# A change to a kernel

A Trainium2 kernel in Tile for eight cores. Each change is traced through the code before it is run; then its result is given, and at the end why.

## The inputs

From the reference program:

~~~python
D_MODEL = 1024
BATCH = 1
SEQ = 1024
DEPTH = 1
CTX_LEN = 256
GRID_W = 64
HG_DK = 128
HG_DV = 128
HG_HEADS = (D_MODEL // 2) // HG_DV
ML_DK = 128
ML_DV = 128
ML_HEADS = (D_MODEL // 2) // ML_DV
HG_KW = HG_HEADS * HG_DK
HG_VW = HG_HEADS * HG_DV
ML_KW = ML_HEADS * ML_DK
ML_VW = ML_HEADS * ML_DV
MIX_WIDTH = HG_VW + ML_VW
HG_CHUNK = 32
ML_CHUNK = 64
CONV_K = 3
N_EXPERTS = 16
EC_CAPACITY = 2
EXPERT_FF = 1024
NORM_EPS = 1e-6
HG_Q = 0
HG_I = HG_Q + HG_KW
HG_G = HG_I + HG_VW
HG_FF = HG_G + HG_VW
ML_Q = HG_FF + 2 * HG_KW
ML_V = ML_Q + 2 * ML_KW
ML_O = ML_V + ML_VW
ML_GATES = ML_O + ML_VW
PROJ_OUT = ML_GATES + 4 * ML_HEADS
kernel_name = "hgrn2_mlstm_ec_moe_diffusion_block"
_drawn_inputs = setup_float32
def setup_float32(seed: int = 0) -> dict:
    key = jax.random.key(0)
    ks = jax.random.split(key, 24)
    f32 = jnp.float32
    nrm = lambda k, shape, s: s * jax.random.normal(k, shape, f32)
    D = D_MODEL
    gate_base = jnp.stack([jnp.zeros((ML_HEADS,), f32), jnp.linspace(3.0, 6.0, ML_HEADS, dtype=f32)])
    ml_gate_b = (jnp.broadcast_to(gate_base, (DEPTH, 2, 2, ML_HEADS)) + nrm(ks[10], (DEPTH, 2, 2, ML_HEADS), 0.1)).reshape(DEPTH, 4 * ML_HEADS)
    return {
        "x": nrm(ks[0], (BATCH, SEQ, D), 1.0),
        "c": nrm(ks[1], (BATCH, D), 1.0),
        "ctx": nrm(ks[2], (BATCH, CTX_LEN, D), 1.0),
        "c_ctx": nrm(ks[3], (D,), 1.0),
        "ada_w": nrm(ks[4], (DEPTH, D, 6 * D), 0.5 * D ** -0.5),
        "ada_b": nrm(ks[5], (DEPTH, 6 * D), 0.02),
        "norm1_w": 1.0 + nrm(ks[6], (DEPTH, D), 0.02),
        "w_in": nrm(ks[7], (DEPTH, D, PROJ_OUT), D ** -0.5),
        "conv_w": nrm(ks[8], (DEPTH, CONV_K, CONV_K, 2 * ML_KW), 1.0 / CONV_K),
        "conv_b": nrm(ks[9], (DEPTH, 2 * ML_KW), 0.02),
        "hg_lb_logits": nrm(ks[11], (DEPTH + 1, 2, HG_KW), 0.5),
        "ml_gate_b": ml_gate_b,
        "hg_norm_w": 1.0 + nrm(ks[12], (DEPTH, HG_VW), 0.02),
        "ml_norm_w": 1.0 + nrm(ks[13], (DEPTH, ML_VW), 0.02),
        "w_out": nrm(ks[14], (DEPTH, MIX_WIDTH, D), MIX_WIDTH ** -0.5),
        "norm2_w": 1.0 + nrm(ks[15], (DEPTH, D), 0.02),
        "router_w": nrm(ks[16], (DEPTH, D, N_EXPERTS), D ** -0.5),
        "exp_w_gate": nrm(ks[17], (DEPTH, N_EXPERTS, D, EXPERT_FF), D ** -0.5),
        "exp_w_up": nrm(ks[18], (DEPTH, N_EXPERTS, D, EXPERT_FF), D ** -0.5),
        "exp_w_down": nrm(ks[19], (DEPTH, N_EXPERTS, EXPERT_FF, D), EXPERT_FF ** -0.5),
        "final_norm_w": 1.0 + nrm(ks[20], (D,), 0.02),
    }
def setup_float32(seed=0):
    import zlib
    import numpy as np
    out = dict(_drawn_inputs(seed))
    spreads = {}
    factors = {'ctx': 4.72,
     'c_ctx': 4.098,
     'ada_b': 3.038,
     'norm1_w': 8.0,
     'conv_b': 64.0,
     'hg_lb_logits': 8.0,
     'hg_norm_w': 8.0,
     'ml_norm_w': 64.0,
     'norm2_w': 8.0,
     'final_norm_w': 8.555,
     'conv_w': 3.255}
    for name, (base, spread) in spreads.items():
        noise = np.random.default_rng([zlib.crc32(name.encode()), seed]).standard_normal(out[name].shape)
        drawn = base * np.exp(spread * noise) if base else spread * noise
        out[name] = __import__('jax').numpy.asarray(drawn.astype(out[name].dtype))
    for name, factor in factors.items():
        out[name] = (out[name] * factor).astype(out[name].dtype)
    return out
def setup_inputs():
    return {k: jnp.asarray(v).astype(jnp.bfloat16) for k, v in setup_float32(0).items()}
~~~

## The kernel

This version passes the check below. Parts that the changes do not touch are left out, as marked.

~~~python
import math
import concourse.bass as bass
from concourse import mybir
from concourse.kernels.custom_comms.mesh import (
    tile_mesh_allgather_device,
    tile_mesh_alltoall_device,
)
from concourse.libnrt import PhysicalAddress
from concourse.replica_groups import get_dma_mask_from_physical, logical_to_physical_core_id
G = [list(range(8))]
AF = mybir.ActivationFunctionType
ALU = mybir.AluOpType
BF = mybir.dt.bfloat16
F32 = mybir.dt.float32
I32 = mybir.dt.int32
U16 = mybir.dt.uint16
HF = mybir.dt.float16
AX = mybir.AxisListType
LN_S = math.log(128.0 ** -0.5 * 0.25)
EPS = 1e-6
def input_shard_spec():
    e = (None, ("core_a", "core_b", "hbm"), None, None)
    return {"exp_w_gate": e, "exp_w_up": e, "exp_w_down": e}
def kernel(tc, ins, outs):
    nc = tc.nc
    V, S, T, P, Y = nc.vector, nc.scalar, nc.tensor, nc.gpsimd, nc.sync
# ... lines 27 to 35 left out
    ):
        def ps(name, shape=(128, 512), dt=F32):
            return psp.tile(list(shape), dt, name=name, tag="ps")
        def psl(name, shape=(128, 512), dt=F32):
            return plp.tile(list(shape), dt, name=name, tag="pl")
        def ld(out, in_):
            tc.keep_in_program_order(Y.dma_start(out=out, in_=in_))
        def pin(i_):
            tc.keep_in_program_order(i_)
        est = tc.sbuf_pool(name="s1", bufs=1)
        s1 = est.__enter__()
        esc = tc.sbuf_pool(name="scr", bufs=3)
        scr = esc.__enter__()
        ifr = cst.tile([128, 128], F32, name="ifr")
        jfr = cst.tile([128, 128], F32, name="jfr")
        iint = s1.tile([128, 128], I32, name="iint")
        jint = s1.tile([128, 128], I32, name="jint")
        P.iota(iint[:], [[1, 128]], base=0, channel_multiplier=0)
        P.iota(jint[:], [[0, 128]], base=0, channel_multiplier=1)
        V.tensor_copy(ifr[:], iint[:])
        V.tensor_copy(jfr[:], jint[:])
        idf = cst.tile([128, 128], F32, name="idf")
        V.tensor_tensor(out=idf[:], in0=ifr[:], in1=jfr[:], op=ALU.is_equal)
        ij = cst.tile([128, 2, 128], BF, name="ij")
        V.tensor_copy(ij[:, 0, :], idf[:])
        idb = ij[:, 0, :]
        revb = ij[:, 1, :]
        idhc = cst.tile([128, 128], HF, name="idhc")
        idh = idhc[:]
        tmpc = s1.tile([128, 128], F32, name="tmpc")
        V.tensor_tensor(out=tmpc[:], in0=ifr[:], in1=jfr[:], op=ALU.add)
        V.tensor_scalar(out=revb, in0=tmpc[:], scalar1=127.0, scalar2=None, op0=ALU.is_equal)
        perm = s1.tile([128, 128], BF, name="perm")
        V.tensor_copy(perm[:], ij[:, bass.ds(dirn, 1), :].rearrange("p o n -> p (o n)"))
        neg = cst.tile([128, 8], F32, name="neg")
        V.memset(neg[:], -0.5)
        vT = cst.tile([128, 128], F32, name="vT")
        m1g = cst.tile([128, 8, 6], F32, name="m1g")
        scb = cst.tile([128, 8, 2], HF, name="scb")
        def start_modulation():
            vps = ps("vps", (128, 16), BF)
            T.transpose(vps[:], rowsA[:], idb[0:16, 0:16])
            cth = cst.tile([128, 16], F32, name="cth")
# ... lines 79 to 88 left out
        rowsA = cst.tile([16, 128], BF, name="rowsA")
        rowsB = cst.tile([58, 128], BF, name="rowsB")
        rowsC = cst.tile([36, 128], BF, name="rowsC")
        ld(out=rowsA[0:8, :], in_=ins["c"][0, :].rearrange("(r p) -> r p", p=128))
        ld(out=rowsA[8:16, :], in_=ins["c_ctx"][:].rearrange("(r p) -> r p", p=128))
        ada1 = s1.tile([128, 8, 256], BF, name="ada1")
# ... lines 95 to 98 left out
        xs = sx.tile([128, 10, 1024], BF, name="xs", offset=0)
        def load_block(s):
            if s < 2:
                blk = dirn * (1 - 2 * s) + s
                src = ins["ctx"][0, bass.ds(blk * 128, 128), :]
            else:
                c = s - 2
                blk = dirn * (7 - 2 * c) + c
                src = ins["x"][0, bass.ds(blk * 128, 128), :]
            ld(out=xs[:, s, :], in_=src)
        kT = sa.tile([128, 9, 128], HF, name="kT")
        sb = sa.tile([128, 8, 128], BF, name="sb")
        pm = sa.tile([128, 10, 128], HF, name="pm")
# ... lines 112 to 122 left out
        m1s = cst.tile([128, 6], F32, name="m1s")
        gate1 = cst.tile([128, 6], F32, name="gate1")
        ss = s1.tile([128, 2, 2], F32, name="ss")
# ... lines 126 to 131 left out
        V.tensor_tensor(out=ss[:, 0, :], in0=ss[:, 0, :], in1=ss[:, 1, :], op=ALU.add)
        V.tensor_scalar(out=ss[:, 0, :], in0=ss[:, 0, :], scalar1=1.0 / 1024, scalar2=EPS, op0=ALU.mult, op1=ALU.add)
        P.tensor_tensor(out=m1s[:, 4:6], in0=ss[:, 0, :], in1=neg[:, 0:2], op=ALU.pow)
# ... lines 135 to 138 left out
        wt = sa.tile([128, 8, 912], BF, name="wt")
        win = ins["w_in"][0].rearrange("(k p) n -> p k n", p=128)
        CQ, CF, CMQ, CMK, CI, CMV, CG, CGO = 0, 128, 256, 384, 512, 640, 768, 784
# ... lines 142 to 157 left out
        gbias = s1.tile([128, 16], BF, name="gbias")
        ld(out=gbias[:], in_=ins["ml_gate_b"][0, :].partition_broadcast(128))
        ada2 = sa.tile([128, 8, 512], BF, name="ada2")
        ld(out=ada2[:], in_=ins["ada_w"][0, :, bass.ds(pid * 512 + 2048, 512)].rearrange("(k p) n -> p k n", p=128))
        m2s = cst.tile([128, 4], F32, name="m2s")
# ... lines 163 to 166 left out
        acol = cst.tile([128, 2, 8], F32, name="acol")
        bcol = cst.tile([128, 2, 8], F32, name="bcol")
# ... lines 169 to 178 left out
                c = s - 2
                rs = m1g[:, bass.ds(dirn * (7 - 2 * c) + c, 1), 4:5]
            V.tensor_scalar(out=pm[:, s, :], in0=perm[:], scalar1=rs.rearrange("p a b -> p (a b)"), scalar2=None, op0=ALU.mult)
        u = sa.tile([128, 8, 1280], HF, name="u")
        n_ev = 0
        for (g0, g1) in ((0, 2), (2, 6), (6, 10)):
            v = 1 if g0 == 0 else 0
            w = (g1 - g0) * 128
            for k in range(8):
                tp = ps("tp")
                for s in range(g0, g1):
                    T.matmul(tp[:, (s - g0) * 128:(s - g0) * 128 + 128], lhsT=xs[:, s, k * 128:k * 128 + 128], rhs=pm[:, s, :],
                             start=True, stop=True)
                dst = u[:, k, g0 * 128:g1 * 128]
                if n_ev % 2 == 0:
                    S.activation(dst, tp[:, 0:w], AF.Identity, scale=acol[:, v, k:k + 1], bias=bcol[:, v, k:k + 1])
                else:
                    V.tensor_scalar(out=dst, in0=tp[:, 0:w], scalar1=acol[:, v, k:k + 1], scalar2=bcol[:, v, k:k + 1],
                                    op0=ALU.mult, op1=ALU.add)
                n_ev += 1
        V.tensor_copy(idhc[:], idf[:])
        tri = s1.tile([128, 128], F32, name="tri")
        V.tensor_tensor(out=tri[:], in0=ifr[:], in1=jfr[:], op=ALU.is_ge)
        onesf = cst.tile([128, 128], F32, name="onesf")
        V.memset(onesf[:], 1.0)
        onesb = s1.tile([128, 512], BF, name="onesb")
        V.memset(onesb[:], 1.0)
        bigm = s1.tile([128, 128], BF, name="bigm")
        V.tensor_scalar(out=bigm[:], in0=tri[:], scalar1=-1e30, scalar2=1e30, op0=ALU.mult, op1=ALU.add)
        xint = s1.tile([128, 128], I32, name="xint")
        V.tensor_tensor(out=xint[:], in0=iint[:], in1=jint[:], op=ALU.bitwise_xor)
        xm = s1.tile([128, 128], F32, name="xm")
        V.tensor_copy(xm[:], xint[:])
        V.tensor_tensor(out=xm[:], in0=xm[:], in1=tri[:], op=ALU.mult)
        masks = {}
        mk_ = s1.tile([128, 128], U16, name="mask0")
        V.tensor_copy(mk_[:], idf[:])
        masks[0] = mk_
        for b in (1, 2, 4, 8):
            m = s1.tile([128, 128], U16, name=f"mask{b}")
            tm = s1.tile([128, 128], F32, name=f"tmask{b}", tag="tmask")
            V.tensor_scalar(out=tm[:], in0=xm[:], scalar1=float(2 * b), scalar2=None, op0=ALU.is_lt)
            V.scalar_tensor_tensor(out=m[:], in0=xm[:], scalar=float(b), in1=tm[:], op0=ALU.is_ge, op1=ALU.mult)
            masks[b] = m
        m = s1.tile([128, 128], U16, name="mask16")
        V.tensor_scalar(out=m[:], in0=xm[:], scalar1=16.0, scalar2=None, op0=ALU.is_ge)
        masks[16] = m
        onesw = cst.tile([128, 2, 128], BF, name="onesw")
        V.memset(onesw[:, 0, :], 1.0)
        V.memset(onesw[:, 1, :], 0.5)
        sel3 = cst.tile([96, 16], BF, name="sel3")
        for i in range(3):
            V.tensor_copy(sel3[32 * i:32 * i + 32, :], idb[32 * i:32 * i + 32, 32 * i:32 * i + 16])
        rkc = cst.tile([128, 8], BF, name="rkc")
        V.memset(rkc[:], 0.0)
        V.memset(rkc[0:1, :], 192.0)
        V.memset(rkc[32:33, 5:8], -0.5)
        order_pe = [True]
        def mm(out, lhsT, rhs, start=True, stop=True):
            i_ = T.matmul(out, lhsT=lhsT, rhs=rhs, start=start, stop=stop)
            if order_pe[0]:
                pin(i_)
        def tr(out, in_, ident):
            i_ = T.transpose(out, in_, ident)
            if order_pe[0]:
                pin(i_)
        def warm(n):
            wp = ps("warm")
            for _ in range(n):
                mm(wp[:], lhsT=onesw[:, 0, :], rhs=g2b[:, 0:512])
        def proj(col, t0, t1, name):
            p_ = ps(name)
            for k in range(8):
                mm(p_[:, 0:t1 - t0], lhsT=wt[:, k, col:col + 128], rhs=u[:, k, t0:t1], start=(k == 0), stop=(k == 7))
            return p_
        lbc = cst.tile([128, 4], F32, name="lbc")
        V.tensor_tensor(out=lbc[:, 0:1], in0=vT[:, 56:57], in1=vT[:, 57:58], op=ALU.subtract)
        S.activation(lbc[:, 1:2], lbc[:, 0:1], AF.Tanh, scale=0.5)
        c2 = cst.tile([128, 4], F32, name="c2")
        V.tensor_scalar(out=c2[:, 0:1], in0=lbc[:, 1:2], scalar1=-0.25, scalar2=0.25, op0=ALU.mult, op1=ALU.add)
        V.tensor_scalar(out=c2[:, 1:2], in0=c2[:, 0:1], scalar1=-1.0, scalar2=None, op0=ALU.mult)
        V.tensor_scalar(out=c2[:, 2:3], in0=c2[:, 0:1], scalar1=-1.0, scalar2=1.0, op0=ALU.mult, op1=ALU.add)
        V.tensor_scalar(out=c2[:, 3:4], in0=c2[:, 0:1], scalar1=0.5, scalar2=None, op0=ALU.mult)
        ff = s1.tile([128, 1280], F32, name="ff")
        kt = s1.tile([128, 1280], HF, name="kt")
        for (t0, t1) in ((0, 256), (256, 768), (768, 1280)):
            zp = proj(CF, t0, t1, "zp")
            tf = scr.tile([128, 512], F32, name="tf", tag="scr")[:, 0:t1 - t0]
# ... lines 267 to 269 left out
        q2 = s1.tile([128, 1024], HF, name="q2")
        qt = s1.tile([128, 1024], HF, name="qt")
        for hf in range(2):
# ... lines 273 to 275 left out
            tq = scr.tile([128, 512], F32, name="tq", tag="scr")
# ... lines 277 to 279 left out
        ssb = s1.tile([128, 8, 128], BF, name="ssb")
        V.memset(ssb[:], 0.0)
        tots = {1: ff}
        for b in (1, 2, 4, 8, 16, 32, 64):
            tots[2 * b] = s1.tile([128, 1280 // (2 * b)], F32, name=f"tot{2 * b}")
        def evac_scores(sp, hf, b):
            V.copy_predicated(ssb[:, 4 * hf:4 * hf + 4, :], masks[b][:].unsqueeze(1).to_broadcast([128, 4, 128]),
                              sp[:].rearrange("p (c n) -> p c n", c=4))
        def decay_tree():
# ... lines 289 to 334 left out
        m2g = cst.tile([128, 8, 4], F32, name="m2g")
        fnw = cst.tile([128, 128], BF, name="fnw")
        rw = cst.tile([128, 8, 16], BF, name="rw")
        wo = wts.tile([128, 8, 1024], BF, name="wo", offset=32768)
        xo = wtb.tile([128, 1024], BF, name="xo")
        wg = wts.tile([128, 2, 8, 1024], BF, name="wg", offset=0)
        wu0 = wtb.tile([128, 8, 1024], BF, name="wu0")
# ... lines 342 to 347 left out
        gate2 = cst.tile([128, 4], F32, name="gate2")
# ... lines 349 to 357 left out
        cws = s1.tile([128, 20], F32, name="cws")
        cwt = s1.tile([128, 2, 2, 9], F32, name="cwt")
        cd = sx.tile([128, 20, 128], BF, name="cd", offset=0)
# ... lines 361 to 369 left out
        pads = [sx.tile([128, 18, 66], HF, name=f"pad{a}", offset=5120 + a * 2400) for a in range(2)]
        cpad = sx.tile([128, 258], HF, name="cpad", offset=9920)
        hv = s1.tile([128, 10, 128], HF, name="hv")
        mv = s1.tile([128, 10, 129], HF, name="mv")
        V.memset(mv[:, :, 128:129], 1.0)
        gts = s1.tile([128, 10, 16], F32, name="gts")
        sndA = s1.tile([128, 8, 128], BF, name="sndA")
        sndB = s1.tile([128, 8, 256], BF, name="sndB")
        def slot_of(c):
            return dirn * (7 - 2 * c) + c
        def token_major(s):
            n = 272 if s < 2 else 400
            vp = ps("vp")
            for k in range(8):
                mm(vp[:, 0:n], lhsT=u[:, k, s * 128:s * 128 + 128], rhs=wt[:, k, CI:CI + n], start=(k == 0), stop=(k == 7))
            S.activation(hv[:, s, :], vp[:, 0:128], AF.Copy)
            S.activation(mv[:, s, 0:128], vp[:, 128:256], AF.Copy)
            S.activation(gts[:, s, :], vp[:, 256:272], AF.Copy)
            if s >= 2:
                S.activation(sndB[:, bass.ds(slot_of(s - 2), 1), 128:256].rearrange("p o n -> p (o n)"), vp[:, 272:400], AF.Copy)
        def conv_proj(a, hf):
            kp = ps("kp")
            for k in range(8):
                mm(kp[:], lhsT=wt[:, k, (CMQ, CMK)[a]:(CMQ, CMK)[a] + 128], rhs=u[:, k, 256 + 512 * hf:768 + 512 * hf],
                   start=(k == 0), stop=(k == 7))
                if k == 3:
                    yield
            S.activation(pads[a][:, 1 + 8 * hf:9 + 8 * hf, 1:65], kp[:].rearrange("p (r c) -> p r c", c=64), AF.Copy)
            yield
# ... lines 399 to 411 left out
        gi = s1.tile([128, 10], F32, name="gi")
        gf = s1.tile([128, 10], F32, name="gf")
        gcl = dirn * 8 + head
        V.tensor_tensor(out=gts[:], in0=gts[:], in1=gbias[:].unsqueeze(1).to_broadcast([128, 10, 16]), op=ALU.add)
        V.tensor_copy(gi[:], gts[:, :, bass.ds(gcl, 1)].rearrange("p s o -> p (s o)"))
        V.tensor_copy(gf[:], gts[:, :, bass.ds(gcl + 4, 1)].rearrange("p s o -> p (s o)"))
        ga = s1.tile([128, 10], F32, name="ga")
# ... lines 419 to 421 left out
        lf = s1.tile([128, 10], F32, name="lf")
        V.scalar_tensor_tensor(out=lf[:], in0=gf[:], scalar=0.0, in1=ga[:], op0=ALU.min, op1=ALU.subtract)
        ce = s1.tile([128, 11], F32, name="ce")
        V.memset(ce[:, 0:1], 0.0)
        V.tensor_tensor_scan(out=ce[:, 1:11], data0=onesf[:, 0:10], data1=lf[:], initial=0.0, op0=ALU.mult, op1=ALU.add)
        bcum = s1.tile([128, 10], F32, name="bcum")
        gg = s1.tile([128, 10], F32, name="gg")
        gsc = s1.tile([128, 10], F32, name="gsc")
        gT = s1.tile([10, 128], F32, name="gT")
        lm = s1.tile([10, 128], F32, name="lm")
        cr = s1.tile([1, 11], F32, name="cr")
        crs = s1.tile([1, 10], F32, name="crs")
        cc = s1.tile([10, 1], F32, name="cc")
        mend = s1.tile([128, 11], F32, name="mend")
        mrow = s1.tile([10, 128], F32, name="mrow")
        mres = [tmpc[0:10, :], xm[0:10, :]]
        mr3 = xint[0:96, :].bitcast(BF)[:, 0:128]
        P.memset(mr3, 0.0)
        em = s1.tile([128, 10], F32, name="em")
        wk = s1.tile([128, 10], F32, name="wk")
        ws = s1.tile([128, 10], F32, name="ws")
        wi = s1.tile([10, 128], BF, name="wi")
        pex = pm[:].bitcast(BF).rearrange("p s n -> p (s n)")[:, 0:1024]
        def gates():
            gps = ps("gps")
            bp, gtp, crp, mcp = gps[:, 0:10], gps[0:10, 128:256], gps[0:1, 16:26], gps[:, 64:74]
            ccp, mep = gps[:, 32:48], gps[:, 48:64]
            mm(bp, lhsT=tri[:], rhs=lf[:], start=True, stop=False)
            mm(bp, lhsT=onesf[:], rhs=ce[:, 0:10], start=False, stop=True)
            V.tensor_copy(bcum[:], bp)
            V.tensor_tensor(out=gg[:], in0=gi[:], in1=bcum[:], op=ALU.subtract)
            V.tensor_scalar(out=gsc[:], in0=gg[:], scalar1=LN_S, scalar2=None, op0=ALU.add)
            yield
            tr(gtp, gg[:], idf[:])
            V.tensor_copy(gT[:], gtp)
            V.tensor_tensor_scan(out=lm[:], data0=gT[:], data1=gT[:], initial=-3e38, op0=ALU.max, op1=ALU.max)
            yield
            mm(crp, lhsT=lm[:, 127:128], rhs=idf[0:10, 0:10])
            V.memset(cr[:, 0:1], 0.0)
            V.tensor_copy(crs[:], crp)
# ... lines 462 to 467 left out
            V.tensor_scalar(out=mrow[:], in0=lm[:], scalar1=cc[:], scalar2=None, op0=ALU.max)
            V.tensor_tensor(out=wk[:], in0=gsc[:], in1=mend[:, 1:11], op=ALU.subtract)
            S.activation(wk[:], wk[:], AF.Exp)
            V.tensor_tensor(out=ws[:], in0=mend[:, 0:10], in1=mend[:, 1:11], op=ALU.subtract)
            S.activation(ws[:], ws[:], AF.Exp)
            S.activation(wi[:], mrow[:], AF.Exp, scale=-1.0, bias=cc[:])
            yield
            tr(mcp, mrow[:], idf[0:10, 0:10])
            V.tensor_copy(mr3[0:10, :], mrow[:])
            V.tensor_tensor(out=mres[0], in0=mrow[:], in1=mr3[0:10, :], op=ALU.subtract)
            V.tensor_copy(mr3[32:42, :], mres[0])
            V.tensor_copy(mres[1], mr3[32:42, :])
            V.tensor_tensor(out=mres[1], in0=mres[0], in1=mres[1], op=ALU.subtract)
            V.tensor_copy(mr3[64:74, :], mres[1])
            V.tensor_tensor(out=em[:], in0=mcp, in1=bcum[:], op=ALU.add)
            S.activation(em[:], em[:], AF.Exp, scale=-1.0)
            yield
            for hf in range(2):
                mbp = ps("mbp")
                for c in range(4 * hf, 4 * hf + 4):
                    o0 = (c % 4) * 128
                    s = c + 2
                    mm(mbp[:, o0:o0 + 128], lhsT=sel3[:, s:s + 1].to_broadcast([96, 128]), rhs=mr3, start=True, stop=False)
                    mm(mbp[:, o0:o0 + 128], lhsT=idb, rhs=bigm[:], start=False, stop=True)
                for c in range(4 * hf, 4 * hf + 4):
                    o0 = (c % 4) * 128
# ... lines 494 to 496 left out
        cfs = [s1.tile([128, 129], F32, name=f"cf{i}") for i in range(4)]
        sfs = [t_[:, 0:128] for t_ in cfs]
        rB = wtb.tile([128, 8, 256], BF, name="rB")
        def hg_states():
# ... lines 501 to 523 left out
            for hf in range(2):
                op_ = psl("hop")
                for c in range(4 * hf, 4 * hf + 4):
                    o0 = (c % 4) * 128
                    mm(op_[:, o0:o0 + 128], lhsT=ssb[:, c, :], rhs=hv[:, c + 2, :], start=True, stop=False)
                    mm(op_[:, o0:o0 + 128], lhsT=qt[:, c * 128:c * 128 + 128], rhs=sb[:, c, :], start=False, stop=True)
                for c in range(4 * hf, 4 * hf + 4):
                    o0 = (c % 4) * 128
# ... lines 532 to 535 left out
        mq = s1.tile([128, 1024], HF, name="mq")
        mk = s1.tile([128, 1280], HF, name="mk")
        mqk = [mq, mk]
        tc_ = sx.tile([128, 256], F32, name="tcv", offset=10496)
        tcs = [sx.tile([128, 512], F32, name=f"tcx{i}", offset=11520 + 2048 * i) for i in range(2)]
        def ctx_proj():
            kp = proj(CMK, 0, 256, "kp")
            S.activation(cpad[:, 1:257], kp[:, 0:256], AF.Copy)
        def ctx_conv():
            yc = ps("yc")
            for j in range(3):
                mm(yc[:, 0:256], lhsT=cd[:, 9 + 3 + j, :], rhs=cpad[:, j:j + 256], start=(j == 0), stop=False)
            mm(yc[:, 0:256], lhsT=cd[:, 19, :], rhs=onesb[:, 0:256], start=False, stop=True)
            S.activation(tc_[:, 0:256], yc[:, 0:256], AF.Tanh, scale=0.5)
            V.scalar_tensor_tensor(out=mk[:, 0:256], in0=tc_[:, 0:256], scalar=1.0, in1=yc[:, 0:256], op0=ALU.add, op1=ALU.mult)
        def conv(a, hf):
            yp = ps("yp")
            yv = yp[:].rearrange("p (r c) -> p r c", c=64)
            for t in range(9):
                i, j = t // 3, t % 3
                mm(yv, lhsT=cd[:, 9 * a + t, :], rhs=pads[a][:, 8 * hf + i:8 * hf + i + 8, j:j + 64], start=(t == 0), stop=False)
                if t == 4:
                    yield
            mm(yp[:], lhsT=cd[:, 18 + a, :], rhs=onesb[:], start=False, stop=True)
            o0 = (256 if a else 0) + 512 * hf
            S.activation(tcs[hf][:], yp[:], AF.Tanh, scale=0.5)
            V.scalar_tensor_tensor(out=mqk[a][:, o0:o0 + 512], in0=tcs[hf][:], scalar=1.0, in1=yp[:], op0=ALU.add, op1=ALU.mult)
            yield
        mkT = sx.tile([128, 9, 128], BF, name="mkT", offset=15616)
        cb = sx.tile([128, 8, 129], BF, name="cb", offset=17920)
# ... lines 566 to 594 left out
        for _ in tree:
# ... lines 596 to 599 left out
        for _ in k0:
# ... lines 601 to 614 left out
        mod2 = cst.tile([128, 32], F32, name="mod2")
        V.tensor_tensor(out=mod2[:], in0=m2g[:].rearrange("p r f -> p (r f)"), in1=vT[:, 24:56], op=ALU.add)
        a2c = cst.tile([128, 8], F32, name="a2c")
        V.scalar_tensor_tensor(out=a2c[:], in0=mod2[:, 16:24], scalar=1.0, in1=vT[:, 58:66], op0=ALU.add, op1=ALU.mult)
        b2c = mod2[:, 8:16]
        modb = cst.tile([128, 32], BF, name="modb")
        V.tensor_copy(modb[:], mod2[:])
        g1b = s1.tile([128, 1024], BF, name="g1b")
        g2b = wtb.tile([128, 1024], BF, name="g2b")
        for (dst, base) in ((g1b, 0), (g2b, 24)):
            for hf in range(2):
                gp = ps("gp")
                for k in range(4):
                    mm(gp[:, k * 128:k * 128 + 128], lhsT=modb[:, base + 4 * hf + k:base + 4 * hf + k + 1].to_broadcast([128, 128]),
                             rhs=idb, start=True, stop=True)
                S.activation(dst[:, 512 * hf:512 * hf + 512], gp[:], AF.Copy)
        nw = cst.tile([128, 8], F32, name="nw")
        V.tensor_scalar(out=nw[:, 0:4], in0=vT[:, 66:70], scalar1=0.5 * math.sqrt(128.0), scalar2=None, op0=ALU.mult)
        V.tensor_scalar(out=nw[:, 4:8], in0=vT[:, 70:74], scalar1=0.5, scalar2=None, op0=ALU.mult)
# ... lines 634 to 636 left out
        rwa = cst.tile([128, 8, 16], HF, name="rwa")
# ... lines 638 to 642 left out
        rbias = cst.tile([128, 16], F32, name="rbias")
# ... lines 644 to 665 left out
        for hf in range(2):
            mm(xps[hf][:], lhsT=idb, rhs=xo[:, 512 * hf:512 * hf + 512], start=True, stop=False)
        gA4 = ff[:, 0:512].rearrange("p (h n) -> p h n", h=4)
        gB = xo[:].bitcast(F32)
        sth = s1.tile([128, 4], F32, name="sth")
# ... lines 671 to 681 left out
        op2 = ps("op2")
        mm(op2[:].rearrange("p (h n) -> p h n", h=4), lhsT=revb, rhs=rB[:, 1::2, 128:256], start=True, stop=True)
        hgp = ps("hgp")
        h3 = hgp[:].rearrange("p (h n) -> p h n", h=4)
        mm(h3, lhsT=idb, rhs=rB[:, 0::2, 0:128], start=True, stop=False)
        mm(h3, lhsT=revb, rhs=rB[:, 1::2, 0:128], start=False, stop=True)
        for h in range(4):
            S.activation(ff[:, 512 + h * 128:640 + h * 128], h3[:, h, :], AF.Square, accum_out=sth[:, h:h + 1])
        P.tensor_scalar(out=sth[:], in0=sth[:], scalar1=128 * EPS, scalar2=None, op0=ALU.add)
        P.tensor_tensor(out=sth[:], in0=sth[:], in1=neg[:, 0:4], op=ALU.pow)
        g_in = rB[:, 0::2, 128:256]
        S.activation(gA4, g_in, AF.Tanh, scale=0.5)
        V.scalar_tensor_tensor(out=gA4, in0=gA4, scalar=1.0, in1=g_in, op0=ALU.add, op1=ALU.mult)
        S.activation(gB, op2[:], AF.Tanh, scale=0.5)
        V.tensor_scalar(out=gB, in0=gB, scalar1=1.0, scalar2=None, op0=ALU.add)
        for hf in range(2):
# ... lines 698 to 701 left out
            for c in range(4 * hf, 4 * hf + 4):
                o0 = (c % 4) * 128
                lt = pt[:, c * 128:c * 128 + 128]
                lq = wq[:, c * 128:c * 128 + 128]
                mm(nump[:, o0:o0 + 128], lhsT=lt, rhs=mv[:, c + 2, 0:128], start=True, stop=False)
                mm(nump[:, o0:o0 + 128], lhsT=lq, rhs=cb[:, c, 0:128], start=False, stop=True)
                mm(denp[:, c % 4:c % 4 + 1], lhsT=lt, rhs=mv[:, c + 2, 128:129], start=True, stop=False)
                mm(denp[:, c % 4:c % 4 + 1], lhsT=lq, rhs=cb[:, c, 128:129], start=False, stop=True)
        rden = s1.tile([128, 8], F32, name="rden")
        def inverse(hf):
            rs = rden[:, 4 * hf:4 * hf + 4]
            pin(S.activation(rs, dens[hf][:], AF.Abs))
            pin(V.tensor_tensor(out=rs, in0=rs, in1=em[:, 2 + 4 * hf:6 + 4 * hf], op=ALU.max))
            pin(V.reciprocal(rs, rs))
        def heads_out(chunks):
            for c in chunks:
                o0 = (c % 4) * 128
                pin(S.activation(sndA[:, bass.ds(slot_of(c), 1), :].rearrange("p o n -> p (o n)"), nums[c // 4][:, o0:o0 + 128], AF.Copy,
                                 scale=rden[:, c:c + 1]))
# ... lines 721 to 724 left out
        for h in range(4):
            pin(V.scalar_tensor_tensor(out=q2[:, h * 128:h * 128 + 128], in0=h3[:, h, :], scalar=sth[:, h:h + 1], in1=gA4[:, h, :],
                                   op0=ALU.mult, op1=ALU.mult))
        warm(4)
        mhp = ps("mhp", (128, 512), HF)
        for k in range(4):
            tr(mhp[:, k * 128:k * 128 + 128], q2[:, k * 128:k * 128 + 128], idh)
        for k in range(4):
            pin(S.activation(q2[:, 512 + k * 128:640 + k * 128], mhp[:, k * 128:k * 128 + 128], AF.Copy, scale=nw[:, k:k + 1]))
        warm(8)
        rA = wtb.tile([128, 8, 128], BF, name="rA")
        tile_mesh_alltoall_device(tc, rA[:], sndA[:], replica_groups=G)
# ... lines 737 to 740 left out
        with tc.tile_pool(name="dp", bufs=1, space=bass.MemoryType.DRAM) as dpool, tc.sbuf_pool(name="s2", bufs=1, reuse_waits="tile") as s2, tc.sbuf_pool(name="so", bufs=1, reuse_waits="tile") as so:
            wd = s2.tile([128, 2, 8, 1024], BF, name="wd")
            wu1 = s2.tile([128, 8, 1024], BF, name="wu1")
# ... lines 744 to 746 left out
            st = s2.tile([128, 16], F32, name="st")
            iob = s2.tile([128, 128], HF, name="iob")
            P.tensor_copy(iob[:], ifr[:])
            epsl = s2.tile([128, 2], F32, name="epsl")
            P.memset(epsl[:, 0:1], EPS)
            pin(S.activation(epsl[:, 1:2], epsl[:, 0:1], AF.Sqrt))
            bst = s2.tile([128, 4, 6], F32, name="bst")
            jk = s2.tile([128, 512], F32, name="jk")
            mlp = ps("mlp")
            m3 = mlp[:].rearrange("p (h n) -> p h n", h=4)
            mm(m3, lhsT=idb, rhs=rA[:, 0::2, :], start=True, stop=False)
            mm(m3, lhsT=revb, rhs=rA[:, 1::2, :], start=False, stop=True)
            mv4 = st[:, 0:8].rearrange("p (h t) -> p h t", t=2)
            for h in range(4):
# ... lines 761 to 764 left out
            xc = so.tile([128, 4, 128], F32, name="xc", offset=0)
            mix = so.tile([128, 512], HF, name="mix", offset=2048)
            for h in range(4):
                V.scalar_tensor_tensor(out=xc[:, h, :], in0=m3[:, h, :], scalar=mv4[:, h, 0:1], in1=gB[:, h * 128:h * 128 + 128],
                                       op0=ALU.subtract, op1=ALU.mult)
            for h in range(4):
                if h % 2 == 0:
# ... lines 772 to 774 left out
            for hf in range(2):
                for k in range(4):
                    mm(xps[hf][:], lhsT=q2[:, 512 + k * 128:640 + k * 128], rhs=woh[:, k, 512 * hf:512 * hf + 512], start=False, stop=False)
            warm(3)
            mxp = ps("mxp", (128, 512), HF)
            for k in range(4):
                tr(mxp[:, k * 128:k * 128 + 128], mix[:, k * 128:k * 128 + 128], idh)
            mixT = so.tile([128, 4, 128], HF, name="mixT", offset=3072)
# ... lines 783 to 788 left out
            x1 = s2.tile([128, 1024], HF, name="x1")
            rsx = s2.tile([128, 4], F32, name="rsx")
            x1T = so.tile([128, 8, 128], HF, name="x1T", offset=10240)
            warm(1)
            for hf in range(2):
                for k in range(4):
# ... lines 795 to 798 left out
            for hf in range(2):
# ... lines 800 to 802 left out
                V.tensor_copy(x1T[:, 4 * hf:4 * hf + 4, :], xtp[:].rearrange("p (k n) -> p k n", k=4))
            warm(1)
            pay = s2.tile([128, 17], F32, name="pay")
            V.tensor_tensor(out=rsx[:, 2:3], in0=rsx[:, 0:1], in1=rsx[:, 1:2], op=ALU.add)
# ... lines 807 to 811 left out
            for k in range(8):
                mm(lgp[:], lhsT=x1T[:, k, :], rhs=rwa[:, k, :], start=(k == 0), stop=(k == 7))
            warm(18)
            lg = s2.tile([128, 16], F32, name="lg")
            mx = s2.tile([128, 2], F32, name="mx")
            V.scalar_tensor_tensor(out=lg[:], in0=lgp[:], scalar=rsx[:, 3:4], in1=rbias[:], op0=ALU.mult, op1=ALU.subtract)
            V.tensor_reduce(out=mx[:, 0:1], in_=lg[:], axis=AX.X, op=ALU.min)
            S.activation(lg[:], lg[:], AF.Exp, scale=-1.0, bias=mx[:, 0:1], accum_out=mx[:, 1:2])
            V.reciprocal(mx[:, 1:2], mx[:, 1:2])
            V.tensor_scalar(out=pay[:, 0:16], in0=lg[:], scalar1=mx[:, 1:2], scalar2=None, op0=ALU.mult)
            x1n = s2.tile([128, 1024], HF, name="x1n")
            pin(V.tensor_scalar(out=x1n[:], in0=x1[:], scalar1=pay[:, 16:17], scalar2=None, op0=ALU.mult))
            payg = s2.tile([128, 8, 17], F32, name="payg")
            tile_mesh_allgather_device(tc, payg[:], pay[:], "R p f -> S p R f", replica_groups=G)
            gate3 = s2.tile([128, 1], F32, name="gate3")
            ld(out=gate3[:], in_=payg[:, 0, 0:1])
            def load_down(e, halves=(0, 1)):
                for hf in halves:
                    ld(out=wd[:, e, 4 * hf:4 * hf + 4, :],
                       in_=ins["exp_w_down"][0, e, 512 * hf:512 * hf + 512, :].rearrange("(k p) n -> p k n", p=128))
            load_down(0)
            x1g = wts.tile([128, 8, 1024], HF, name="x1g", offset=32768)
            tile_mesh_allgather_device(tc, x1g[:], x1n[:], "R p f -> S p R f", replica_groups=G)
            x1d = dpool.tile([1024, 1024], HF, name="x1d")
            ld(out=x1d[:, :].rearrange("(r p) n -> p r n", p=128), in_=x1g[:])
            load_down(1, (0,))
            af = s2.tile([128, 2, 8], F32, name="af")
            key = s2.tile([128, 2, 8], I32, name="key")
            kidx = s2.tile([128, 8], I32, name="kidx")
# ... lines 841 to 844 left out
            tid = s2.tile([128, 8], I32, name="tid")
            P.iota(tid[:], [[128, 8]], base=0, channel_multiplier=1)
            V.tensor_copy(af[:].rearrange("p e r -> p r e"), payg[:, :, bass.ds(pid * 2, 2)])
            afr = s2.tile([128, 2, 8, 2], HF, name="afr")
# ... lines 849 to 851 left out
            x1r = s2.tile([128, 8, 128], HF, name="x1r")
            tile_mesh_alltoall_device(tc, x1r[:], x1[:].rearrange("p (r n) -> p r n", r=8), replica_groups=G)
            k3 = s2.tile([128, 3, 32], BF, name="k3")
            kres = s2.tile([128, 2, 16], F32, name="kres")
            kfl = keyf.rearrange("p e r -> p (e r)")
            V.memset(k3[:, :, 16:32], 0.0)
            V.tensor_copy(k3[:, 0, 0:16], kfl)
            V.tensor_tensor(out=kres[:, 0, :], in0=kfl, in1=k3[:, 0, 0:16], op=ALU.subtract)
            V.tensor_copy(k3[:, 1, 0:16], kres[:, 0, :])
            V.tensor_tensor(out=k3[:, 2, 0:16], in0=kres[:, 0, :], in1=k3[:, 1, 0:16], op=ALU.subtract)
            ktp3 = ps("ktp3", (96, 128), BF)
            tr(ktp3[:], k3[:].rearrange("p i c -> p (i c)"), idb)
            kT3 = s2.tile([96, 128], BF, name="kT3")
            V.tensor_copy(kT3[:], ktp3[:])
            arow = so.tile([128, 2, 1024], F32, name="arow", offset=4096)
            cmps = [so.tile([128, 1024], BF, name=f"cmp{i}", offset=12288 + 2048 * i) for i in range(8)]
            zb = s2.tile([128, 128], BF, name="zb")
            V.memset(zb[:], 0.0)
            ohs = s2.tile([128, 2, 1024], BF, name="ohs")
            xsT = s2.tile([128, 8, 256], HF, name="xsT")
            gcol = s2.tile([128, 2], F32, name="gcol")
            yr = []
            def spread_keys(e):
                for hf in range(2):
                    ap_ = ps("arp")
                    for r in range(4):
                        c_ = 8 * e + 4 * hf + r
                        mm(ap_[:, r * 128:r * 128 + 128], lhsT=sel3[:, c_:c_ + 1].to_broadcast([96, 128]), rhs=kT3[:])
                    if hf == 0:
                        pin(V.tensor_copy(arow[:, e, 0:512], ap_[:]))
                    else:
                        pin(S.activation(arow[:, e, 512:1024], ap_[:], AF.Copy))
            rank = s2.tile([128, 2, 8], F32, name="rank")
            oht = s2.tile([128, 2, 8, 128], HF, name="oht")
            def compare(rows):
                for r in rows:
                    kc = keyf[:, 0, r:r + 1]
                    if r >= 5:
                        pin(S.activation(cmps[r][:], arow[:, 0, :], AF.Sign, scale=-1.0, bias=kc))
                    elif r == 4:
                        P.tensor_scalar(out=cmps[r][:], in0=arow[:, 0, :], scalar1=kc, scalar2=None, op0=ALU.is_lt)
                    else:
                        pin(V.tensor_scalar(out=cmps[r][:], in0=arow[:, 0, :], scalar1=kc, scalar2=None, op0=ALU.is_lt))
            def one_hot(e):
                for r in range(8):
                    pin(V.tensor_scalar(out=oht[:, e, r, :], in0=iob[:], scalar1=rank[:, e, r:r + 1], scalar2=None, op0=ALU.is_equal))
            def count():
                rkp = ps("rkp", (128, 8))
                mm(rkp[:], lhsT=onesw[:, 0, :], rhs=rkc[:], start=True, stop=False)
                for r in (0, 5, 1, 2, 6, 3, 4, 7):
                    for b in range(8):
                        mm(rkp[:, b:b + 1], lhsT=cmps[r][:, b * 128:b * 128 + 128], rhs=onesw[:, 1 if r >= 5 else 0, 0:1],
                           start=False, stop=(r == 7 and b == 7))
                    if r != 4:
                        warm(1)
                pin(V.tensor_copy(rank[:, 0, :], rkp[:]))
                one_hot(0)
            def row_ranks():
                nkey = s2.tile([128, 8], F32, name="nkey")
                pin(V.tensor_scalar(out=nkey[:], in0=keyf[:, 1, :], scalar1=-1.0, scalar2=None, op0=ALU.mult))
                for r in range(8):
                    if r >= 4:
                        pin(S.activation(cmps[r][:], arow[:, 1, :], AF.Sign, bias=nkey[:, r:r + 1], accum_out=rank[:, 1, r:r + 1]))
                    else:
                        pin(V.tensor_scalar(out=cmps[r][:], in0=arow[:, 1, :], scalar1=keyf[:, 1, r:r + 1], scalar2=0.0, op0=ALU.is_gt,
                                            op1=ALU.add, accum_out=rank[:, 1, r:r + 1]))
                pin(V.tensor_scalar(out=rank[:, 1, 4:8], in0=rank[:, 1, 4:8], scalar1=0.5, scalar2=511.5, op0=ALU.mult, op1=ALU.add))
                one_hot(1)
            def slot_major(e):
                hp = psl("hp", (128, 1024), HF)
                for r in range(8):
                    tr(hp[:, r * 128:r * 128 + 128], oht[:, e, r, :], idh)
                return hp
            def share_slots(e, hp):
                pin(S.activation(ohs[:, e, :], hp[:], AF.Copy))
                tile_mesh_allgather_device(tc, ohas[e][:], ohs[:, e, :], "R p f -> S p R f", replica_groups=G)
            def gates_of(e):
                gp = ps("gp", (128, 2))
                for r in range(8):
                    mm(gp[:], lhsT=oht[:, e, r, :], rhs=afr[:, e, r, :], start=(r == 0), stop=(r == 7))
                return gp
            def modulate(e, banks):
                for k in range(8):
                    dst = xsT[:, k, e * 128:e * 128 + 128]
                    n = 8 // len(banks)
                    src = banks[k // n][:, (k % n) * 128:(k % n) * 128 + 128]
                    if k // n % 2 == 1:
                        pin(V.tensor_scalar(out=dst, in0=src, scalar1=a2c[:, k:k + 1], scalar2=b2c[:, k:k + 1], op0=ALU.mult, op1=ALU.add))
                    else:
                        pin(S.activation(dst, src, AF.Identity, scale=a2c[:, k:k + 1], bias=b2c[:, k:k + 1]))
            def dispatch():
                dps = [ps("dp", (128, 256)) for _ in range(4)]
                for dp in dps[0:2]:
                    mm(dp[:], lhsT=zb[:], rhs=g2b[:, 0:256], start=True, stop=False)
                def spread(k, r):
                    mm(dps[k // 2][:, (k % 2) * 128:(k % 2) * 128 + 128], lhsT=x1g[:, r, k * 128:k * 128 + 128], rhs=oht[:, 0, r, :],
                       start=(k >= 4 and r == 0), stop=(r == 7 and (k >= 4 or k % 2 == 1)))
# ... lines 949 to 957 left out
            def fetch():
                gp = gates_of(1)
                row = s2.tile([128, 1], I32, name="row")
                pin(V.tensor_copy(row[:], gp[:, 1:2]))
                pin(V.tensor_scalar(out=gcol[:, 1:2], in0=gp[:, 0:1], scalar1=1.0 / 1024, scalar2=None, op0=ALU.mult))
                P.indirect_dma_start(xrow[:], None, x1d[:, :], bass.IndirectOffsetOnAxis(ap=row[:, 0:1], axis=0))
                gate4 = s2.tile([128, 1], HF, name="gate4")
                ld(out=gate4[:], in_=xrow[:, 0:1])
                load_down(1, (1,))
            def fetched():
                banks = [ps("xrp", (128, 512), HF) for _ in range(2)]
                for k in range(8):
                    tr(banks[k // 4][:, (k % 4) * 128:(k % 4) * 128 + 128], xrow[:, k * 128:k * 128 + 128], idh)
                modulate(1, banks)
            xrow = s2.tile([128, 1024], HF, name="xrow")
            hTs = [s2.tile([128, 8, 128], BF, name=f"hT{e}") for e in range(2)]
            def gate_up(e, hf):
# ... lines 975 to 984 left out
                th = s2.tile([128, 512], F32, name=f"th{hf}")
# ... lines 986 to 990 left out
            def down(e, between=None):
                got = None
                ysb = s2.tile([128, 8, 128], BF, name=f"ysb{e}")
# ... lines 994 to 1001 left out
                yrv = s2.tile([128, 8, 128], BF, name=f"yr{e}")
# ... lines 1003 to 1006 left out
            def zslice(b):
                return zps[b // 2][:, (b % 2) * 128:(b % 2) * 128 + 128]
            def combine(e, q):
                if e == 0:
                    zps.append(psl(f"zp{q}") if q < 2 else ps(f"zp{q}"))
                    mm(zps[q][:, 0:256].rearrange("p (b n) -> p b n", b=2), lhsT=idb, rhs=x1r[:, 2 * q:2 * q + 2, :],
                       start=True, stop=False)
                for b in (2 * q, 2 * q + 1):
                    for r in range(8):
                        mm(zslice(b), lhsT=ohas[e][:, r, b * 128:b * 128 + 128], rhs=yr[e][:, r, :], start=False,
                           stop=(e == 1 and r == 7 and b % 2 == 1))
            ohas = [so.tile([128, 8, 1024], BF, name=f"oha{e}", offset=16384 * e) for e in range(2)]
# ... lines 1019 to 1034 left out
            def middle():
                fetched()
                share_slots(0, hp0)
            down(0, middle)
            zg = wu0[:].rearrange("p k n -> p (k n)").bitcast(F32).rearrange("p (h r n) -> p h r n", h=4, r=8)
            sqg = s2.tile([128, 4, 8, 2], F32, name="sqg")
            P.memset(sqg[:], 0.0)
            zw = s2.tile([128, 4, 128], F32, name="zw")
            zwb = zw[:].bitcast(BF)
            sqs = s2.tile([128, 4, 2], F32, name="sqs")
# ... lines 1045 to 1052 left out
            epsc = s2.tile([128, 2], F32, name="epsc")
# ... lines 1054 to 1058 left out
            ot = wts.tile([128, 8, 1024], BF, name="ot", offset=18432)
            rf = s2.tile([128, 8], F32, name="rf")
            zgb = zg.bitcast(BF)
            def roots(q):
                rfh = rf[:, 2 * q:2 * q + 2]
                pin(V.tensor_reduce(out=rfh, in_=sqg[:, q, :, :].rearrange("p r b -> p b r"), axis=AX.X, op=ALU.add))
                pin(S.activation(rfh, rfh, AF.Sqrt, bias=epsc[:, 0:1]))
            def scale(b, eng):
                o4 = ot[:, b, :].rearrange("p (r n) -> p r n", r=8)
                src = zgb[:, b // 2, :, 128 * (b % 2):128 * (b % 2) + 128]
                if eng is S:
                    pin(S.activation(o4, src, AF.Copy, scale=rf[:, b:b + 1]))
                else:
                    pin(V.tensor_scalar(out=o4, in0=src, scalar1=rf[:, b:b + 1], scalar2=None, op0=ALU.mult))
            def columns(q):
                combine(1, q)
                pin(V.tensor_tensor(out=zwb[:, q, :].rearrange("p (b n) -> p b n", b=2),
                                    in0=zps[q][:, 0:256].rearrange("p (b n) -> p b n", b=2),
                                    in1=fnw[:].unsqueeze(1).to_broadcast([128, 2, 128]), op=ALU.mult))
                for b in range(2):
                    pin(S.activation(jk[:, 0:128], zslice(2 * q + b), AF.Square, accum_out=sqs[:, q, b:b + 1]))
# ... lines 1080 to 1118 left out
~~~

## The check

Each version is built for the chip and then run in the instruction-level simulator with its race detector on. The run must end, and the outputs must be finite and agree with the reference within bounds. A version can fail by a data race, a semaphore race, a deadlock, NaN or inf, wrong values, a read of memory that it has not written, or a refusal by the build. The simulator fills memory that was never written with NaN and refuses most reads of bytes that still belong to an earlier tile. Tile gives a tile its slot at its first write; tiles of one tag take their slots in the order in which the code first writes them, while other ready work may be reordered; a deadlock over slots is found when the kernel is built.

## Change 1, to the kernel above

~~~diff
--- before.py
+++ after.py
@@ -52,12 +52,12 @@
         jint = s1.tile([128, 128], I32, name="jint")
         P.iota(iint[:], [[1, 128]], base=0, channel_multiplier=0)
         P.iota(jint[:], [[0, 128]], base=0, channel_multiplier=1)
-        V.tensor_copy(ifr[:], iint[:])
-        V.tensor_copy(jfr[:], jint[:])
+        pin(V.tensor_copy(ifr[:], iint[:]))
+        pin(V.tensor_copy(jfr[:], jint[:]))
         idf = cst.tile([128, 128], F32, name="idf")
-        V.tensor_tensor(out=idf[:], in0=ifr[:], in1=jfr[:], op=ALU.is_equal)
+        pin(V.tensor_tensor(out=idf[:], in0=ifr[:], in1=jfr[:], op=ALU.is_equal))
         ij = cst.tile([128, 2, 128], BF, name="ij")
-        V.tensor_copy(ij[:, 0, :], idf[:])
+        pin(V.tensor_copy(ij[:, 0, :], idf[:]))
         idb = ij[:, 0, :]
         revb = ij[:, 1, :]
         idhc = cst.tile([128, 128], HF, name="idhc")
@@ -67,6 +67,8 @@
         V.tensor_scalar(out=revb, in0=tmpc[:], scalar1=127.0, scalar2=None, op0=ALU.is_equal)
         perm = s1.tile([128, 128], BF, name="perm")
         V.tensor_copy(perm[:], ij[:, bass.ds(dirn, 1), :].rearrange("p o n -> p (o n)"))
+        onesb = s1.tile([128, 512], BF, name="onesb")
+        V.memset(onesb[:], 1.0)
         neg = cst.tile([128, 8], F32, name="neg")
         V.memset(neg[:], -0.5)
         vT = cst.tile([128, 128], F32, name="vT")
@@ -179,6 +181,9 @@
                 c = s - 2
                 rs = m1g[:, bass.ds(dirn * (7 - 2 * c) + c, 1), 4:5]
             V.tensor_scalar(out=pm[:, s, :], in0=perm[:], scalar1=rs.rearrange("p a b -> p (a b)"), scalar2=None, op0=ALU.mult)
+        wp = ps("warm")
+        for _ in range(12):
+            T.matmul(wp[:], lhsT=onesb[:, 0:128], rhs=onesb[:], start=True, stop=True)
         u = sa.tile([128, 8, 1280], HF, name="u")
         n_ev = 0
         for (g0, g1) in ((0, 2), (2, 6), (6, 10)):
@@ -190,7 +195,7 @@
                     T.matmul(tp[:, (s - g0) * 128:(s - g0) * 128 + 128], lhsT=xs[:, s, k * 128:k * 128 + 128], rhs=pm[:, s, :],
                              start=True, stop=True)
                 dst = u[:, k, g0 * 128:g1 * 128]
-                if n_ev % 2 == 0:
+                if n_ev % 2 == 0 or n_ev == 5:
                     S.activation(dst, tp[:, 0:w], AF.Identity, scale=acol[:, v, k:k + 1], bias=bcol[:, v, k:k + 1])
                 else:
                     V.tensor_scalar(out=dst, in0=tp[:, 0:w], scalar1=acol[:, v, k:k + 1], scalar2=bcol[:, v, k:k + 1],
@@ -201,28 +206,25 @@
         V.tensor_tensor(out=tri[:], in0=ifr[:], in1=jfr[:], op=ALU.is_ge)
         onesf = cst.tile([128, 128], F32, name="onesf")
         V.memset(onesf[:], 1.0)
-        onesb = s1.tile([128, 512], BF, name="onesb")
-        V.memset(onesb[:], 1.0)
         bigm = s1.tile([128, 128], BF, name="bigm")
-        V.tensor_scalar(out=bigm[:], in0=tri[:], scalar1=-1e30, scalar2=1e30, op0=ALU.mult, op1=ALU.add)
+        P.tensor_scalar(out=bigm[:], in0=tri[:], scalar1=-1e30, scalar2=1e30, op0=ALU.mult, op1=ALU.add)
         xint = s1.tile([128, 128], I32, name="xint")
         V.tensor_tensor(out=xint[:], in0=iint[:], in1=jint[:], op=ALU.bitwise_xor)
         xm = s1.tile([128, 128], F32, name="xm")
-        V.tensor_copy(xm[:], xint[:])
-        V.tensor_tensor(out=xm[:], in0=xm[:], in1=tri[:], op=ALU.mult)
+        P.tensor_copy(xm[:], xint[:])
+        P.tensor_tensor(out=xm[:], in0=xm[:], in1=tri[:], op=ALU.mult)
         masks = {}
         mk_ = s1.tile([128, 128], U16, name="mask0")
-        V.tensor_copy(mk_[:], idf[:])
+        P.tensor_copy(mk_[:], idf[:])
         masks[0] = mk_
+        ge = {}
+        for b in (1, 2, 4, 8, 16):
+            ge[b] = s1.tile([128, 128], U16, name=f"mask_ge{b}")
+            P.tensor_scalar(out=ge[b][:], in0=xm[:], scalar1=float(b), scalar2=None, op0=ALU.is_ge)
+        masks[16] = ge[16]
         for b in (1, 2, 4, 8):
-            m = s1.tile([128, 128], U16, name=f"mask{b}")
-            tm = s1.tile([128, 128], F32, name=f"tmask{b}", tag="tmask")
-            V.tensor_scalar(out=tm[:], in0=xm[:], scalar1=float(2 * b), scalar2=None, op0=ALU.is_lt)
-            V.scalar_tensor_tensor(out=m[:], in0=xm[:], scalar=float(b), in1=tm[:], op0=ALU.is_ge, op1=ALU.mult)
-            masks[b] = m
-        m = s1.tile([128, 128], U16, name="mask16")
-        V.tensor_scalar(out=m[:], in0=xm[:], scalar1=16.0, scalar2=None, op0=ALU.is_ge)
-        masks[16] = m
+            masks[b] = ge[b]
+            P.tensor_tensor(out=ge[b][:], in0=ge[b][:], in1=ge[2 * b][:], op=ALU.subtract)
         onesw = cst.tile([128, 2, 128], BF, name="onesw")
         V.memset(onesw[:, 0, :], 1.0)
         V.memset(onesw[:, 1, :], 0.5)
~~~

### Trace

1. The hunks in order.
 - Constants: four V instructions (`ifr`, `jfr`, `idf`, `ij[:, 0, :]`) are wrapped in `pin`.
 - `onesb` (s1, [128, 512] BF) and its memset move up to before `neg`.
 - After the `pm` loop: `wp = ps("warm")`, tag `ps`, and 12 unpinned matmuls that read `onesb`.
 - Evacuation of `u`: trip `n_ev == 5` goes to S instead of V.
 - Masks: `bigm`, the copy to `xm`, the product with `tri` and `mask0` go to P. `mask1` to `mask16` and `tmask` become `mask_ge1` to `mask_ge16`, with in-place subtractions on P.

2. The pins. `def pin(i_)` stands before `est = tc.sbuf_pool(...)`, so the name exists. Could pinning make a cycle? The pinned order is `ifr`, `jfr`, `idf`, `ij`. `ifr` waits on `P.iota(iint...)`, `jfr` on the second iota, `idf` on both copies, and `ij` on `idf`. The iotas wait on nothing in V. Every later pinned instruction, the `ld` transfers included, follows these four in the text, so all the added edges point forward. No cycle arises.

3. `onesb`. Who writes it before the first read? `V.memset(onesb[:], 1.0)` now precedes the `wp` matmuls in the code, and Tile generates the semaphore from that write to the TensorE read. The removed pair stood after the `u` loop. No printed line between the new place and the old one uses `onesb` except the new matmuls. Later reads, `rhs=onesb[:, 0:256]` in `ctx_conv` and `rhs=onesb[:]` in `conv`, still see 1.0, since no printed line writes it again. The name is created once, so no second tile takes its slot.

4. The `wp` matmuls. `lhsT=onesb[:, 0:128]` is [128, 128] BF and `rhs` is [128, 512] BF. The output is [128, 512] F32, 2048 bytes per partition, which is one bank exactly. Trips 0, 5 and 11 all have `start=True, stop=True`, so each overwrites the same bank with 128.0. The Trainium skill's PSUM page says `first_mm` clears the bits of the bank and overwrites; nothing accumulates and nothing reads the result. Could clearing the bits harm an open group? The bank belongs to `wp` alone while it lives, and the `tp` matmuls that follow each have `start=True` too.

5. Slots of tag `ps`. Can the new tile block the rotation? `wp` is first written after the earlier `ps` tiles and before the first `tp`. Its matmuls need `onesb` and a free slot. If no slot is free, one comes free when some earlier tile's readers end, and those readers belong to earlier code and do not need `wp` or any `tp`. `wp` has no readers, so it is released after its 12th matmul. `tp` number 0 then takes its turn. The existing `warm(n)` has the same unread form. Its local `wp` is separate from this outer name, which no printed line reads later. No deadlock follows.

6. `n_ev == 5`. For `g0 = 0`, `k` runs 0 to 7, so `n_ev` 5 is `k = 5`, `v = 1`, `w = 256`. The S form is `Identity(scale*x + bias)` with `acol[:, 1, 5:6]` and `bcol[:, 1, 5:6]`; the V form is mult then add with the same operands. Trip 4 is S, 5 is now S, 6 is S, 7 is V. The later loops have `n_ev` 8 to 23 and are unaffected. ScalarE may read PSUM and writes HF to SBUF here, so the operands are legal and the values agree.

7. Operands moved to P. Does any touch PSUM? `bigm`, `tri`, `xint`, `xm`, `idf` and the masks are all SBUF tiles, all on partitions 0 to 127. `tensor_scalar` with a comparison on P already occurs in `compare` (`op0=ALU.is_lt`), and `tensor_copy` in `P.tensor_copy(iob[:], ifr[:])`. `bitwise_xor` stays on V. For `bigm`: where `tri` is 1, -1e30 + 1e30 gives 0 with one fp32 constant of each sign; where it is 0, 1e30 is rounded to BF as before.

8. Is the mask arithmetic equal to the old form? The old form was (xm >= b) * (xm < 2b). The first loop writes `ge[1]`, `ge[2]`, `ge[4]`, `ge[8]`, `ge[16]` as 0 or 1. The second runs b = 1, 2, 4, 8:
 - b = 1: `ge[1] -= ge[2]`, with `ge[2]` still raw.
 - b = 2: `ge[2] -= ge[4]`, with `ge[4]` raw; `ge[1]` has already used the old `ge[2]`.
 - b = 8: `ge[8] -= ge[16]`, and `ge[16]` is never altered.
 
 For xm = 5 the raw values are 1, 1, 1, 0, 0, which become 0, 0, 1, 0, 0: only mask 4, as before. For xm = 0 all are 0. For xm = 100 the raw values are all 1 and become 0, 0, 0, 0, 1: only mask 16.

9. Can the unsigned subtraction underflow? xm >= 2b implies xm >= b, so the results are 1-1, 1-0 or 0-0. Neither fp32 nor integer arithmetic goes negative. The in-place output has the same address and dtype as in0, an element-by-element update.

10. Ordering among Pool instructions. The Trainium skill warns that consecutive Pool instructions are no barrier between the Q7 cores. Each Pool read here of what Pool wrote is of the same partitions that the same core wrote, and what orders these accesses is that Tile tracks them all, the read of `ge[2]` by the b = 1 step before the write at b = 2 included. The reuses `xint` -> `mr3` (`P.memset(mr3, 0.0)`), `xm` -> `mres[1]` and `tmpc` -> `mres[0]` write after the earlier readers of `xint`, `xm` and `tmpc` in the code, with access history tracked; `mr3` is a bitcast of the same tile `xint`.

11. Keys and slots. `evac_scores` reads `masks[b]` in U16; the keys 0, 1, 2, 4, 8 and 16 all exist before and after. Part of `decay_tree` is left out, but the key set and dtype are unchanged. Do the five `ge` tiles share one slot with `bufs=1`? They carry different names, and the `tots[2 * b] = s1.tile(..., name=f"tot{2 * b}")` loop relies on distinct names giving distinct slots under the same kind of assignment. Space: five masks of 256 bytes as before, while `tmask` (512 bytes) goes, so s1 shrinks.

12. Weighing. The riskiest new access is the in-place chain on `ge`, closed by the ascending order of `for b in (1, 2, 4, 8)`, which reads `ge[2 * b]` before it is altered. The next is the `wp` slot, closed by its lack of readers and its single input `onesb`. No fault was found on any schedule; the version is forecast to pass.

Verdict before the run: it passes the check (chance of passing: 90 in 100).

### Result

The version passed the check.

## Why change 1 passed

A near version was refused by the build:

~~~text
AssertionError: tensor_tensor on nc.gpsimd: bitwise_xor on dt.int32 tiles has no Pool-engine integer datapath (neuron-cc: NCC_EBIR039 "Integer operation bitwise_xor with dtype int32 not supported on Pool engine"); the 32-bit integer ops there are add, subtract, mult, divide and pow; the bit-vector ops and bypass run on nc.vector.tensor_tensor, mod and abs_max on neither engine's tensor_tensor
~~~

From that version to this one:

~~~diff
--- before.py
+++ after.py
@@ -210,5 +210,5 @@
         P.tensor_scalar(out=bigm[:], in0=tri[:], scalar1=-1e30, scalar2=1e30, op0=ALU.mult, op1=ALU.add)
         xint = s1.tile([128, 128], I32, name="xint")
-        P.tensor_tensor(out=xint[:], in0=iint[:], in1=jint[:], op=ALU.bitwise_xor)
+        V.tensor_tensor(out=xint[:], in0=iint[:], in1=jint[:], op=ALU.bitwise_xor)
         xm = s1.tile([128, 128], F32, name="xm")
         P.tensor_copy(xm[:], xint[:])
@@ -218,13 +218,12 @@
         P.tensor_copy(mk_[:], idf[:])
         masks[0] = mk_
+        ge = {}
+        for b in (1, 2, 4, 8, 16):
+            ge[b] = s1.tile([128, 128], U16, name=f"mask_ge{b}")
+            P.tensor_scalar(out=ge[b][:], in0=xm[:], scalar1=float(b), scalar2=None, op0=ALU.is_ge)
+        masks[16] = ge[16]
         for b in (1, 2, 4, 8):
-            m = s1.tile([128, 128], U16, name=f"mask{b}")
-            tm = s1.tile([128, 128], F32, name=f"tmask{b}", tag="tmask")
-            P.tensor_scalar(out=tm[:], in0=xm[:], scalar1=float(2 * b), scalar2=None, op0=ALU.is_lt)
-            P.scalar_tensor_tensor(out=m[:], in0=xm[:], scalar=float(b), in1=tm[:], op0=ALU.is_ge, op1=ALU.mult)
-            masks[b] = m
-        m = s1.tile([128, 128], U16, name="mask16")
-        P.tensor_scalar(out=m[:], in0=xm[:], scalar1=16.0, scalar2=None, op0=ALU.is_ge)
-        masks[16] = m
+            masks[b] = ge[b]
+            P.tensor_tensor(out=ge[b][:], in0=ge[b][:], in1=ge[2 * b][:], op=ALU.subtract)
         onesw = cst.tile([128, 2, 128], BF, name="onesw")
         V.memset(onesw[:, 0, :], 1.0)
~~~

The easiest place to break was the engine for `bitwise_xor`. The rule comes from the build message: on int32 tiles "bitwise_xor ... has no Pool-engine integer datapath", and the bit-vector ops "run on nc.vector.tensor_tensor". The near version wrote `P.tensor_tensor(out=xint[:], ..., op=ALU.bitwise_xor)` and was refused. In the passing version the same line begins with `V.`, and the work moved to P stands on both sides of it, `bigm` above and `P.tensor_copy(xm[:], xint[:])` and the mask lines below, all on SBUF operands.

The near version also had `P.scalar_tensor_tensor(...)` in the mask loop. The build stopped at the xor, so whether that line would be accepted is not run. The passing version replaces it with `tensor_scalar` compares and subtractions.

Those subtractions are in place, and the ascending loop keeps them right: `ge[b]` subtracts `ge[2 * b]` before trip 2b alters it, and `ge[16]` is never altered. For xm = 5 the raw masks 1, 1, 1, 0, 0 become 0, 0, 1, 0, 0, as `is_ge` times `is_lt` gave.

The other new access, `wp` under tag `ps`, needs a free slot and `onesb`, whose memset now stands above it. Nothing reads `wp`, so its slot comes free after 12 matmuls.

On a chip. No chip run of this version is shown, and a pass in the simulator leaves that open.

The trace in hindsight. The forecast was right. Steps 7 and 8 decided it: step 7 kept the xor apart with "`bitwise_xor` stays on V", and step 8 ran the subtraction chain by hand. Recomputed: 512 F32 columns are 2048 bytes, one bank; `n_ev` 5 is `k = 5`, `v = 1`, `w = 256`; a U16 mask row is 256 bytes and `tmask` 512. Step 7 leaned on existing P instructions for legality and gave no reason why the xor had to stay on V; the message supplies it. The result settles the doubts of step 5 on `wp`'s slot and step 11 on the `ge` slots. Step 11 touched the left-out part of `decay_tree` but rested only on the unchanged keys and dtype.

To carry over. When elementwise work moves from VectorE to GPSIMD, check each op with its dtype separately: int32 `bitwise_xor` must stay on the Vector engine. When masks are then differenced in place, run the loop order by hand to see that each operand is read before it is overwritten.
